# A change to a kernel

A Trainium2 kernel in raw Bass. Each change is traced through the code before it is run; then its result is given, and at the end why.

## The inputs

From the reference program:

~~~python
D_MODEL = 2048
BATCH = 1
SEQ = 512
DEPTH = 1
N_META = 16
RMS_EPS = 1e-6
HEAD_DIM = 128
ATT_Q_HEADS = 8
ATT_KV_HEADS = 2
ATT_GROUP = ATT_Q_HEADS // ATT_KV_HEADS
WINDOW = 128
ATT_BLOCK = 128
ROPE_THETA = 500000.0
ROPE_DIM = HEAD_DIM // 4
HGRN_HEADS = 8
HGRN_DK = 128
HGRN_DV = 128
HGRN_CHUNK = 64
ATT_WIDTH = ATT_Q_HEADS * HEAD_DIM
HGRN_WIDTH = HGRN_HEADS * HGRN_DV
MIX_WIDTH = ATT_WIDTH + HGRN_WIDTH
Q_COLS = ATT_Q_HEADS * HEAD_DIM
KV_COLS = ATT_KV_HEADS * HEAD_DIM
HK = HGRN_HEADS * HGRN_DK
HV = HGRN_HEADS * HGRN_DV
IN_SPLITS = [Q_COLS, KV_COLS, KV_COLS, HK, HK, HV, HV]
IN_COLS = sum(IN_SPLITS)
PEER_HEADS = 8
PEER_NKEYS = 128
PEER_N = PEER_NKEYS * PEER_NKEYS
PEER_DKEY = 256
PEER_DHALF = PEER_DKEY // 2
PEER_TOPK = 16
PEER_TOKEN_BLOCK = 128
kernel_name = "hymba_swa_sink_hgrn2_peer_block"
_drawn_inputs = setup_inputs
def setup_inputs(seed: int = 0) -> dict:
    key = jax.random.key(seed)
    ks = jax.random.split(key, 16)
    f32 = jnp.float32
    def nrm(k, shape, scale):
        return jax.random.normal(k, shape, f32) * scale
    return {
        "x": nrm(ks[0], (BATCH, SEQ, D_MODEL), 1.0),
        "meta_tokens": nrm(ks[1], (N_META, D_MODEL), 1.0),
        "hgrn_lb_logits": nrm(ks[2], (DEPTH + 1, HK), 0.5),
        "ln_mix_g": 1.0 + nrm(ks[3], (DEPTH, D_MODEL), 0.02),
        "w_in": nrm(ks[4], (DEPTH, D_MODEL, IN_COLS), D_MODEL ** -0.5),
        "q_norm_g": 1.0 + nrm(ks[5], (DEPTH, HEAD_DIM), 0.02),
        "k_norm_g": 1.0 + nrm(ks[6], (DEPTH, HEAD_DIM), 0.02),
        "attn_sinks": nrm(ks[7], (DEPTH, ATT_Q_HEADS), 0.5),
        "hgrn_norm_g": 1.0 + nrm(ks[8], (DEPTH, HV), 0.02),
        "w_out": nrm(ks[9], (DEPTH, MIX_WIDTH, D_MODEL), MIX_WIDTH ** -0.5),
        "ln_ffn_g": 1.0 + nrm(ks[10], (DEPTH, D_MODEL), 0.02),
        "peer_w_q": nrm(ks[11], (DEPTH, D_MODEL, PEER_HEADS * PEER_DKEY), D_MODEL ** -0.5),
        "peer_sub_keys": nrm(ks[12], (DEPTH, PEER_HEADS, 2, PEER_NKEYS, PEER_DHALF), PEER_DHALF ** -0.5),
        "peer_u": nrm(ks[13], (DEPTH, PEER_N, D_MODEL), D_MODEL ** -0.5),
        "peer_v": nrm(ks[14], (DEPTH, PEER_N, D_MODEL), 0.25),
    }
def setup_inputs(seed=0):
    import zlib
    import numpy as np
    out = dict(_drawn_inputs(seed))
    spreads = {}
    factors = {'ln_mix_g': 3.263,
     'q_norm_g': 8.0,
     'k_norm_g': 8.0,
     'attn_sinks': 8.0,
     'hgrn_norm_g': 13.053,
     'ln_ffn_g': 26.136}
    for name, (base, spread) in spreads.items():
        noise = np.random.default_rng([zlib.crc32(name.encode()), seed]).standard_normal(out[name].shape)
        drawn = base * np.exp(spread * noise) if base else spread * noise
        out[name] = __import__('jax').numpy.asarray(drawn.astype(out[name].dtype))
    for name, factor in factors.items():
        out[name] = (out[name] * factor).astype(out[name].dtype)
    return out
~~~

## The kernel

This version passes the check below. Parts that the changes do not touch are left out, as marked.

~~~python
import itertools
from contextlib import ExitStack
import numpy as np
import concourse.bass as bass
from concourse import mybir
ALU = mybir.AluOpType
ACT = mybir.ActivationFunctionType
AX = mybir.AxisListType
F32 = mybir.dt.float32
F32R = mybir.dt.float32r
U32 = mybir.dt.uint32
U8 = mybir.dt.uint8
P = 128
D = 2048
DC = D // P
T = 512
# ... lines 17 to 31 left out
PH, NK, TOPK = 8, 128, 16
PC = 512
KB = 1024
DENSE_TB = 3
TD = DENSE_TB * P
# ... lines 37 to 39 left out
        self.eng, self.sem, self.n, self.reg, self.per = eng, sem, 0, None, 0
# ... lines 41 to 67 left out
def norm_rows(nc, tag, tiles, gain, parts, ident, place, kb, first_loads=None, more_loads=None,
# ... lines 69 to 77 left out
    with ExitStack() as ctx:
        def sem(name):
            used.append(ctx.enter_context(nc.semaphore(f"{tag}_{name}")))
            return used[-1]
# ... lines 82 to 102 left out
        def _(act):
            act.wait_ge(chain, 1)
            for i, (rows, m, col, src) in enumerate(tiles):
# ... lines 106 to 109 left out
                act.activation(squares[0:m, :], rows, ACT.Square,
# ... lines 111 to 135 left out
        def empty(dve, i):
            rows, m, col, src = tiles[i]
            for g in range(groups):
# ... lines 139 to 142 left out
                dve.tensor_tensor(whole[:, k % 4, :, 0:m], banks[k % 4][:, :, 0:m],
                                  gain[:, 4 * g:4 * g + 4].unsqueeze(2).to_broadcast([P, 4, m]),
# ... lines 145 to 192 left out
    def __init__(self, nc, tag, place, kb, src, span=SPAN):
# ... lines 194 to 257 left out
def project(nc, stream, hn, nat, nat_meta, meta_row, turned, ident, spent):
    used = []
    with ExitStack() as ctx:
        def sem(name):
            used.append(ctx.enter_context(nc.semaphore(f"proj_{name}")))
            return used[-1]
# ... lines 264 to 357 left out
        def _(act):
# ... lines 359 to 379 left out
            def keep_meta(p):
                act.wait_ge(meta_turned, p - GATE_PIECE)
                act.copy(turned[:, pl(p * 4 - 4 * (NAT_PIECES + 1), 4), 0:M], turn_bank[:, :, :])\
# ... lines 383 to 407 left out
def pl(start, count):
    return bass.ds(start, count)
def attend(nc, place, kb, nat, nat_meta, turned_cols, mix, cst, load_keep, spent):
    pairs = GROUP * TB // 2
    qk = GROUP + 1
    with ExitStack() as ctx:
        def sem(name):
            return ctx.enter_context(nc.semaphore(f"att_{name}"))
# ... lines 416 to 449 left out
        def normed_rows(eng, link, g):
            here = rows[:, g]
            rstd = stat[:, g, 3, 0:TB * qk].rearrange("p (t h) -> p t h", h=qk)
            for tb in range(TB):
                eng.tensor_tensor(here[:, tb, 0:GROUP, :],
                                  nat[:, Q_PIECE + g, tb, :].rearrange("p (h d) -> p h d", d=HD),
                                  rstd[:, tb, 0:GROUP].unsqueeze(2).to_broadcast([P, GROUP, HD]),
                                  ALU.mult)
            link(eng.tensor_tensor(here[:, :, GROUP, :], nat[:, KV_PIECE, :, g * HD:(g + 1) * HD],
                                   rstd[:, :, GROUP:qk].to_broadcast([P, TB, HD]), ALU.mult))
            link(eng.tensor_tensor(here, here, cst["qk_gain"][:, :, :].unsqueeze(1)
                                   .to_broadcast([P, TB, qk, HD]), ALU.mult))
            rotate(eng, link, here[:, :, :, 0:HALF], here[:, :, :, HALF:ROPE],
                   rot[:, g, 0], rot[:, g, 1],
                   cst["cos"][:, :, :].unsqueeze(2).to_broadcast([P, TB, qk, HALF]),
                   cst["sin"][:, :, :].unsqueeze(2).to_broadcast([P, TB, qk, HALF]))
# ... lines 466 to 471 left out
        def _(pool):
            link = Count(pool, pool_chain).link
            for g in range(KVH):
# ... lines 475 to 478 left out
                link(pool.tensor_tensor(meta, nat_meta[:, KV_PIECE, g * HD:(g + 1) * HD],
                                        stat[0:M, g, 3, TB * qk:].to_broadcast([M, HD]), ALU.mult))
# ... lines 481 to 487 left out
            for j in range(2):
                gain = cst["hgrn_gain"][:, j * PC:(j + 1) * PC].unsqueeze(1).to_broadcast([P, TB, PC])
# ... lines 490 to 493 left out
        def _(act):
# ... lines 495 to 497 left out
            for g in range(KVH):
                act.activation(squares[:, :, 0:GROUP, :],
                               nat[:, Q_PIECE + g, :, :].rearrange("p t (h d) -> p t h d", d=HD),
                               ACT.Square)
                act.activation(squares[:, :, GROUP, :], nat[:, KV_PIECE, :, g * HD:(g + 1) * HD],
                               ACT.Square)
                act.activation(rows_meta[:, g, 1, :], nat_meta[:, KV_PIECE, g * HD:(g + 1) * HD],
                               ACT.Square).then_inc(squared, 1)
                root(g)
            act.activation(as_gates, output_gates, ACT.Sigmoid).then_inc(opened, 1)
            for g in range(KVH):
# ... lines 509 to 519 left out
                for s in range(pairs + 1):
                    if s < pairs:
# ... lines 522 to 525 left out
                        for u in range(2):
                            act.activation(probs[:, s % 2, u, :], logits[:, s % 2, u, :], ACT.Exp,
                                           bias=neg_top[:, s, u:u + 1],
                                           accum_out=den[:, s, u:u + 1])
                        act.activation(sink_exp[:, s, :], neg_top[:, s, :], ACT.Exp,
                                       bias=sinks[:, h:h + 1]).then_inc(exp_done, 1)
# ... lines 532 to 539 left out
        def _(dve):
# ... lines 541 to 558 left out
            for g in range(KVH):
# ... lines 560 to 565 left out
                link(dve.tensor_copy(sinks[:, :], cst["sinks"][:, pl(g * GROUP, GROUP)]))
                dve.tensor_copy(kT[:, 0:M], t_bank[:, 0, 0:M]).then_inc(key_out, 1)
                for s in range(pairs + 2):
                    if s < pairs:
                        h, a = where(s)
                        mask = cst["mask"][:, 1:2, :].to_broadcast([P, 2, KEYS]) if a \
# ... lines 572 to 588 left out
                    if s >= 2:
# ... lines 590 to 592 left out
                        dve.tensor_tensor(mix[:, 2 * a:2 * a + 2, pl(g * (GROUP * HD) + h * HD, HD)],
                                          o_bank[r % 2][:, :, :],
                                          inv[:, r, :].unsqueeze(2).to_broadcast([P, 2, HD]),
                                          ALU.mult).then_inc(out_free, 1)
        @block.tensor
        def _(pe):
            ident = cst["ident"]
            pe.sem_inc(out_done, 1)
            for g in range(KVH):
# ... lines 602 to 614 left out
                for s in range(pairs + 2):
# ... lines 616 to 646 left out
                    if s >= 2:
# ... lines 648 to 652 left out
                        value = pl(g * HD + KVH * HD, HD)
# ... lines 654 to 672 left out
def recur(nc, place, kb, nat, nat_meta, turned, mix, cst, stream):
    grams = LEVELS + 1
    with ExitStack() as ctx:
        def sem(name):
            return ctx.enter_context(nc.semaphore(f"rec_{name}"))
# ... lines 678 to 681 left out
        gaps = place("rec_gaps", [P, 2, T], F32, kb + 33)
# ... lines 683 to 697 left out
        apart, bounded = sem("apart"), sem("bounded")
# ... lines 699 to 711 left out
        def value(h, c):
            return nat[:, h // 4 + HI_PIECE, c, pl((h % 4) * HD, HD)]
# ... lines 714 to 720 left out
        def _(pool):
            pool.wait_ge(keys_ready, 1)
            pool.wait_ge(summed, 1)
            with pool.Fori(0, RH) as h:
                b_real = logs[:, h, M:L]
                def gap(l):
                    m = P >> (l + 1)
                    b, d = split(b_real, l), split(gaps[:, l % 2, :], l)
                    edge = b[:, :, 0, m - 1:m].to_broadcast([P, T // (2 * m), m])
# ... lines 730 to 738 left out
                gap(0)
                gap(1)
                pool.wait_ge(gram_done, grams * h + 1)
                pool.tensor_copy(k_now[:, :], keys[:, h, M:L]).then_inc(copied, 1)
                for l in range(2, LEVELS):
                    gap(l)
        @block.scalar
        def _(act):
            for counter in (decay_ready, edge_ready, out_copied):
                act.sem_inc(counter, 1)
            act.wait_ge(apart, 1)
            act.activation(lb[:, 0, :], diff[:, :], ACT.Sigmoid)
            act.activation(lb[:, 1, :], diff[:, :], ACT.Sigmoid, scale=-1.0).then_inc(bounded, 1)
            for part in HEAD_HALVES:
                act.activation(logs[:, part], gate[:, part], ACT.Sigmoid).then_inc(opened, 1)
            for part in HEAD_HALVES:
                act.activation(keys[:, part], gate[:, part], ACT.Sigmoid, scale=-1.0)\
# ... lines 756 to 761 left out
            def copy_out(h):
                act.wait_ge(out_done, h + 1)
                for tb in range(TB):
                    act.activation(squares[:, :], o_bank[:, tb, :], ACT.Square,
                                   accum_out=stat[:, 0, tb, pl(h - 1, 1)]).then_inc(squared, 1)
                    act.wait_ge(squared, (h - 1) * TB + (tb + 1))
                act.copy(mix[:, :, pl(h * HD + (QH - 1) * HD, HD)], o_bank[:, :, :])\
                    .then_inc(out_copied, 1)
            def head(h, first):
# ... lines 771 to 778 left out
                for l in range(LEVELS):
# ... lines 780 to 783 left out
                    act.activation(decays[:, b, :], gaps[:, b, :], ACT.Exp)\
# ... lines 785 to 799 left out
        def _(pe):
# ... lines 801 to 803 left out
            with pe.Fori(0, RH) as h:
                pe.wait_ge(copied, h + 1)
                pe.wait_ge(gram_out, grams * h + 1)
                for c in range(TB):
                    last = pe.matmul(g_bank[0][:, c, :], k_now[:, c * P:(c + 1) * P],
                                     query[:, h, pl(M + c * P, P)], start=True, stop=True)
                last.then_inc(gram_done, 1)
                for l in range(LEVELS):
# ... lines 812 to 826 left out
                    if l == 2:
# ... lines 828 to 831 left out
                        pe.matmul(u_bank[:, TB - 1, :], k_outT[0:M, TB - 1, :],
                                  nat_meta[:, h // 4 + HI_PIECE, pl((h % 4) * HD, HD)],
# ... lines 834 to 843 left out
        def _(dve):
            dve.sem_inc(gram_out, 1)
            dve.tensor_tensor(diff[:, :], cst["lb_logits"][:, 0, :], cst["lb_logits"][:, 1, :],
                              ALU.subtract).then_inc(apart, 1)
# ... lines 848 to 866 left out
            with dve.Fori(0, RH) as h:
# ... lines 868 to 870 left out
                dve.tensor_tensor(gap_out[:, M:L].rearrange("p (c t) -> p c t", t=P),
                                  by_chunk[:, :, P - 1:P].to_broadcast([P, TB, P]), by_chunk,
                                  ALU.subtract)
                dve.tensor_tensor(gap_out[:, 0:M], logs[:, h, M - 1:M].to_broadcast([P, M]),
# ... lines 875 to 885 left out
                def pick(l):
# ... lines 887 to 889 left out
                    dve.copy_predicated(
                        scores[:, :, :],
                        cst["level_mask"][:, l, :].unsqueeze(1).to_broadcast([P, TB, P]),
# ... lines 893 to 903 left out
                dve.tensor_tensor(scores[:, :, :], g_bank[0][:, :, :],
                                  cst["ident"][:, :].unsqueeze(1).to_broadcast([P, TB, P]),
# ... lines 906 to 936 left out
def mix_out(nc, stream, mix, mixT, h, x, cst):
    hi, lo = mixT
    with ExitStack() as ctx:
        def sem(name):
            return ctx.enter_context(nc.semaphore(f"out_{name}"))
# ... lines 942 to 993 left out
        def _(dve):
# ... lines 995 to 1000 left out
            with dve.Fori(0, OUT_PIECES) as p:
                for tb in range(TB):
# ... lines 1003 to 1006 left out
                    cols = h[:, tb, pl(p * PC, PC)]
# ... lines 1008 to 1012 left out
def route(nc, place, kb, stream, xT, picks, cst, plain_stored):
    with ExitStack() as ctx:
        def sem(name):
            return ctx.enter_context(nc.semaphore(f"route_{name}"))
        qT = place("route_qT", [P, 2, T], F32, kb)
        sc = place("route_scores", [P, 4, TB, NK], F32, kb + 4)
        rest = place("route_rest", [P, 2, TB, NK], F32, kb + 12)
        cand = place("route_cand", [P, TB, CANDS], F32, kb + 16)
        cand_rest = place("route_cand_rest", [P, TB, CANDS], F32, kb + 18)
        hot = place("route_hot", [P, 2, 2, TB, TOPK, TOPK], F32, kb + 20)
# ... lines 1023 to 1036 left out
        s_bank = [[ctx.enter_context(nc.psum_tensor(f"route_s{s}{k}", [P, TB, NK], F32))
# ... lines 1038 to 1049 left out
        def _(pool):
            def weigh(m, s):
                pool.wait_ge(places_met, m - 1)
                for c in range(2):
                    last = pool.tensor_tensor(
                        hot[:, s, c], hot[:, s, c],
                        idx_f[:, s, c].unsqueeze(2).to_broadcast([P, TB, TOPK, TOPK]), ALU.mult)
# ... lines 1057 to 1098 left out
        def _(act):
# ... lines 1100 to 1129 left out
            act.activation(picks[2][:, :, :], picks[2][:, :, :], ACT.Exp).then_inc(exp_done, 1)
        @block.vector
        def _(dve):
            count = Count(dve, chain)
            link = count.link
# ... lines 1135 to 1139 left out
                    cols = slice(8 * part, 8 * part + 8)
                    src = rows if part == 0 else rests
                    for r, v in zip(src, values):
                        last = dve.max(out=v[:, cols], in_=r)
                    link(last)
                    take_wait()
                    for r, v, p in zip(src, values, places):
                        last = dve.max_index(out=p[:, cols], in_max=v[:, cols], in_values=r)
                    if part == 0:
                        for r, t, v in zip(rows, rests, values):
                            last = dve.match_replace(out=t, in_to_replace=v[:, cols],
                                                     in_values=r, imm_value=-3.0e38)
                    link(last)
                    take_wait()
            def keep(m, s):
                dve.wait_ge(hot_done, m)
                for c in range(2):
                    last = dve.tensor_reduce(picks[c][:, :, pl(m * TOPK - TOPK, TOPK)], hot[:, s, c],
                                             AX.X, ALU.add)
                link(last)
            def head(m, s, first):
                dve.wait_ge(s_out, m * 2 + 2)
                both = [(c, tb) for c in range(2) for tb in range(TB)]
                top16([sc[:, 2 * s + c, tb, :] for c, tb in both],
                      [rest[:, c, tb, :] for c, tb in both],
                      [val[:, c, tb, :] for c, tb in both], [idx[:, c, tb, :] for c, tb in both])
                dve.sem_inc(scores_used, 1)
                dve.tensor_copy(idx_f[:, s], idx[:, :, :, :])
                for ranks, width, at in ((slice(0, WIDE), TOPK, 0),
                                         (slice(WIDE, TOPK), NARROW, WIDE * TOPK)):
                    rows = ranks.stop - ranks.start
                    last = dve.tensor_tensor(
                        cand[:, :, at:at + rows * width].rearrange("p b (i j) -> p b i j", j=width),
                        val[:, 0, :, ranks].unsqueeze(3).to_broadcast([P, TB, rows, width]),
                        val[:, 1, :, 0:width].unsqueeze(2).to_broadcast([P, TB, rows, width]),
                        ALU.add)
                link(last)
                tiles = range(TB)
                top16([cand[:, b, :] for b in tiles], [cand_rest[:, b, :] for b in tiles],
                      [best[:, b, :] for b in tiles], [pos[:, 0, b, :] for b in tiles])
                dve.tensor_copy(picks[2][:, :, pl(m * TOPK, TOPK)], best[:, :, :])
                dve.tensor_scalar(pos[:, 1], pos[:, 0], 4, None, ALU.logical_shift_right)
                dve.tensor_scalar(pos[:, 2], pos[:, 0], 2, None, ALU.logical_shift_right)
                dve.tensor_scalar(pos[:, 3], pos[:, 0], NARROW - 1, None, ALU.bitwise_and)
                link(dve.tensor_scalar(pos[:, 0], pos[:, 0], TOPK - NARROW, None, ALU.bitwise_and))
                link(dve.tensor_copy(quarterf[:, :, :, :], pos[:, :, :, :]))
                link(dve.scalar_tensor_tensor(pos_f[:, 0], quarterf[:, 2], -(WIDE * TOPK // NARROW - WIDE),
                                              quarterf[:, 1], ALU.add, ALU.max))
                link(dve.scalar_tensor_tensor(pos_f[:, 1], pos_f[:, 0], WIDE - 0.5, quarterf[:, 0],
                                              ALU.is_lt, ALU.mult))
                link(dve.tensor_tensor(pos_f[:, 1], pos_f[:, 1], quarterf[:, 3], ALU.add))
                if not (first and m == 0):
                    keep(m, 1 - s)
                for c in range(2):
                    last = dve.tensor_tensor(
                        hot[:, s, c].rearrange("p b n r -> p (b n) r"),
                        pos_f[:, c].rearrange("p b n -> p (b n)").unsqueeze(2)
                        .to_broadcast([P, TB * TOPK, TOPK]),
                        cst["iota"][:, 0:TOPK].unsqueeze(1).to_broadcast([P, TB * TOPK, TOPK]),
                        ALU.is_equal)
                last.then_inc(places_met, 1)
            dve.wait_ge(plain_stored, 16)
            head(0, 0, True)
            head(1, 1, True)
            with dve.Fori(1, PH // 2) as i:
                count.enter(i - 1, 2 * HEAD_LINKS)
                for s in range(2):
                    head(i * 2 + s, s, False)
                count.leave(PH // 2 - 1)
            gates = picks[2][:, :, :].rearrange("p b (h n) -> p b h n", n=TOPK)
            tops = total[:, 0]
            link(dve.tensor_copy(tops, gates[:, :, :, 0]))
            dve.tensor_tensor(gates, gates, tops.unsqueeze(3).to_broadcast([P, TB, PH, TOPK]),
                              ALU.subtract).then_inc(shifted, 1)
            keep(PH, 1)
            dve.wait_ge(exp_done, 1)
            link(dve.tensor_reduce(total[:, 1], gates, AX.X, ALU.add))
            link(dve.reciprocal(total[:, 1], total[:, 1]))
            dve.tensor_tensor(gates, gates, total[:, 1].unsqueeze(3)
                              .to_broadcast([P, TB, PH, TOPK]), ALU.mult)
# ... lines 1220 to 1226 stand in the diff
        def sem(name):
            return ctx.enter_context(nc.semaphore(f"table_{name}"))
# ... lines 1229 to 1234 stand in the diff
        block = ctx.enter_context(nc.Block())
        @block.sync
        def _(sp):
            sp.wait_ge(turned, 3)
            sp.wait_ge(picks_kept, 2)
            at_turned(sp)
            with sp.Fori(0, PARTS // 2) as q:
                for s in range(2):
                    sp.wait_ge(banks_out, q * (2 * slots_of_part) + (slots_of_part * (s + 1) + SLOTS))
                    sp.dma_start(table[q * 2 + s], stages[s][:]).then_inc(stored[s], 16)
        @block.tensor
        def _(pe):
            pe.sem_inc(banks_done, SLOTS)
            for k in range(3):
                for tb in range(TB):
                    last = pe.transpose(t_bank[k][:, tb, :], picks[k][:, tb, :], cst["ident"][:, :])
                last.then_inc(turned, 1)
# ... lines 1252 to 1257 stand in the diff
                                         start=True, stop=True)
                    last.then_inc(banks_done, 1)
        @block.vector
        def _(dve):
            last = TB - 1
            dve.scalar_tensor_tensor(sparse["experts"][:, :], picks[0][:, last, :], float(NK),
                                     picks[1][:, last, :], ALU.mult, ALU.add).then_inc(picks_kept, 1)
            dve.tensor_copy(sparse["gates"][:, :], picks[2][:, last, :]).then_inc(picks_kept, 1)
            for k in range(3):
                dve.wait_ge(turned, k + 1)
# ... lines 1268 to 1281 stand in the diff
                                                      picksT[:, 2, pl(start + j, 1)],
                                                      ALU.is_equal, ALU.mult)
                    gated_hot.then_inc(gated, 1)
# ... lines 1285 to 1290 stand in the diff
                with act.Fori(0, TABLE_TOKENS // run) as i:
                    for s in range(SLOTS):
                        act.wait_ge(banks_done, i * SLOTS + (slots_of_part * q + s + SLOTS + 1))
# ... lines 1294 to 1299 stand in the diff
STEPS_OF_MACRO = 8
CHUNKS = 2 * STEPS_OF_MACRO
TASKS = 2 * STEPS_OF_MACRO
FIRST_MIX = MACROS // 2
RAW_SLOTS, ROW_SLOTS, NOW = 4, 4, 4
SPLITS = (("v", 0), ("u", 2), ("u", 3), ("v", 1), ("u", 4), ("v", 2), ("v", 3), ("u", 5))
def experts(nc, place, h, xT, raw, loaded, loads, table, table_stored, out, sparse):
    xh, xl = xT
    load_u, load_v = loads
    with ExitStack() as ctx:
        def sem(name):
            return ctx.enter_context(nc.semaphore(f"exp_{name}"))
        uh = place("exp_uh", [P, 2, DC, P], F32R, 32)
        ul = place("exp_ul", [P, 2, DC, P], F32R, 48)
        vh = place("exp_vh", [P, 2, KEYS_OF_MACRO, PC], F32R, 128)
        vl = place("exp_vl", [P, 2, KEYS_OF_MACRO, PC], F32R, 144)
        ah = place("exp_ah", [P, KEYS_OF_MACRO, TD], F32R, 160)
        al = place("exp_al", [P, KEYS_OF_MACRO, TD], F32R, 166)
        gates = place("exp_gates", [P, 2, TD], F32, 192)
        act_f = place("exp_act", [P, 2, TD], F32, 195)
        rows = [place(f"exp_rows{s}", [P, HALF_D], F32, kb) for s, kb in enumerate((88, 92, 172, 200))]
        dots = place("exp_dots", [P, 2, P], F32, 199)
        weights = place("exp_weights", [P, P], F32, 204)
        now = place("exp_now", [P, 2, NOW], U32, 204.5)
        gates_in = [sem(f"gates_in{b}") for b in range(2)]
        high, low = sem("high"), sem("low")
        a_done, gelu_done, weighted, a_high, a_split = (sem("a_done"), sem("gelu_done"),
                                                        sem("weighted"), sem("a_high"), sem("a_split"))
        o_done, o_out, stored = sem("o_done"), sem("o_out"), sem("stored")
        now_ready, waited, task_done = sem("now_ready"), sem("waited"), sem("task_done")
        rows_in = [sem(f"rows_in{s}") for s in range(ROW_SLOTS)]
        dots_summed, dots_open, weights_ready = sem("dots_summed"), sem("dots_open"), sem("weights_ready")
        a_bank = [ctx.enter_context(nc.psum_tensor(f"exp_a{b}", [P, T], F32)) for b in range(2)]
        o_bank = [ctx.enter_context(nc.psum_tensor(f"exp_o{b}", [P, PC], F32)) for b in range(2 * DENSE_TB)]
        block = ctx.enter_context(nc.Block())
        units = DENSE_TB * (D // PC)
        def wait(eng, s, value):
            if not isinstance(value, int) or value > 0:
                eng.wait_ge(s, value)
        def is_last(m):
            return isinstance(m, int) and m == MACROS - 1
        def split_of(m, step):
            kind, which = SPLITS[step]
            return None if kind == "u" and which >= KEYS_OF_MACRO and is_last(m) else (kind, which)
        def chunk_of(m, step, half):
            return 2 * step + half - (2 if is_last(m) and step > KEYS_OF_MACRO else 0)
        def run(eng, macro, between=None):
            macro(0, "dot")
            with eng.Fori(1, FIRST_MIX) as m:
                macro(m, "dot")
            if between:
                between()
            with eng.Fori(FIRST_MIX, MACROS - 1) as m:
                macro(m, "mix")
            macro(MACROS - 1, "mix")
        def pick(m, kind, t):
            return m * (TASKS // 2) + (t // 2 - (P if kind == "mix" else 0))
        def part(tile, kind, which, half):
            if kind == "u":
                return tile[:, which % 2, half * (DC // 2):(half + 1) * (DC // 2), :]\
                    .rearrange("p c e -> p (c e)")
            return tile[:, which % 2, 2 * half:2 * half + 2, :].rearrange("p k d -> p (k d)")
        @block.sync
        def _(sp):
            def macro(m, kind):
                for step, half in itertools.product(range(STEPS_OF_MACRO), range(2)):
                    split = split_of(m, step)
                    if split is not None:
                        c = chunk_of(m, step, half)
                        sp.wait_ge(low, m * CHUNKS + (c + 1))
                        kind_of, which = split
                        if kind_of == "u":
                            load_u(sp, m * KEYS_OF_MACRO + which, half, c % RAW_SLOTS)
                        else:
                            load_v(sp, m, which, half, c % RAW_SLOTS)
                    if half == 0 and 1 <= step <= KEYS_OF_MACRO:
                        key = step - 1
                        wait(sp, weighted, m * KEYS_OF_MACRO + (key - 1))
                        sp.dma_start(gates[:, key % 2, :].rearrange("p (q t) -> p q t", q=PARTS),
                                     table[:, :, m * KEYS_OF_MACRO + key, :].rearrange("q j t -> j q t"))\
# ... lines 1380 to 1382 left out
            run(sp, macro)
            columns = out.rearrange("(b p) d -> p b d", p=P)
            for dc in range(D // PC):
                cols = slice(dc * PC, (dc + 1) * PC)
                sp.wait_ge(o_out, (MACROS - 1) * units + DENSE_TB * (dc + 1))
                sp.dma_start(columns[:, 0:DENSE_TB, cols], h[:, 0:DENSE_TB, cols]).then_inc(stored, 16)
            sp.wait_ge(task_done, MACROS * TASKS)
            sp.dma_start(out[TD:T, :], h[:, TB - 1, :]).then_inc(stored, 16)
            sp.wait_ge(stored, 16 * (D // PC + 1))
        @block.gpsimd
        def _(pool):
            def macro(m, kind):
                for t in range(TASKS):
                    slot, turn, place_now = t % ROW_SLOTS, t // (2 * NOW), t // 2 % NOW
                    if t % (2 * NOW) == 0:
                        pool.tensor_copy(now[:, turn, :],
                                         sparse["experts"][:, pl(pick(m, kind, t), NOW)]).then_inc(now_ready, 1)
# ... lines 1400 to 1402 left out
                    pool.indirect_dma_start(
                        rows[slot][:, :], None, sparse["u" if kind == "dot" else "v"],
                        bass.IndirectOffsetOnAxis(ap=now[:, turn, place_now:place_now + 1], axis=0),
                        element_offset=t % 2 * (NK * NK * HALF_D)).then_inc(rows_in[slot], 16)
            run(pool, macro)
        @block.tensor
        def _(pe):
            def u_step(m, key):
# ... lines 1411 to 1413 left out
                bank = a_bank[b][:, 0:TD].rearrange("p (b t) -> p b t", t=P)
# ... lines 1415 to 1450 left out
            run(pe, macro)
        @block.scalar
        def _(act):
# ... lines 1454 to 1466 left out
            def macro(m, kind):
                for step in range(STEPS_OF_MACRO):
# ... lines 1469 to 1471 left out
                    if after_u:
                        act.wait_ge(a_done, done)
                        wait(act, a_split, done - 2)
                        act.activation(act_f[:, key % 2, :], a_bank[key % 2][:, 0:TD], ACT.Gelu_apprx_tanh)\
# ... lines 1476 to 1490 left out
            run(act, macro, between)
        @block.vector
        def _(dve):
# ... lines 1494 to 1503 left out
            def task(m, kind, t):
                slot, half = t % ROW_SLOTS, t % 2
                dve.wait_ge(rows_in[slot], 16 * (m * (TASKS // ROW_SLOTS) + (t // ROW_SLOTS + 1)))
                if kind == "dot":
                    done = dve.scalar_tensor_tensor(rows[slot][:, :], rows[slot][:, :], 1.0,
                                                    sparse["x"][:, half, :], ALU.mult, ALU.mult,
                                                    accum_out=dots[:, half, pl(pick(m, kind, t), 1)])
                else:
                    sums = h[:, TB - 1, half * HALF_D:(half + 1) * HALF_D]
                    dve.wait_ge(task_done, m * TASKS + (t - 1))
                    done = dve.scalar_tensor_tensor(sums, rows[slot][:, :],
                                                    weights[:, pl(pick(m, kind, t), 1)], sums,
# ... lines 1516 to 1545 left out
            def between():
# ... lines 1547 to 1550 left out
                dve.tensor_tensor(weights[:, :], weights[:, :], sparse["gates"][:, :], ALU.mult)\
# ... lines 1552 to 1555 left out
            dve.wait_ge(sparse["x_in"], 16)
            run(dve, macro, between)
            add_out(MACROS - 1, D // PC - 1)
def shape_constants():
# ... lines 1560 to 1568 left out
    return {
        "iota": np.broadcast_to(np.arange(P, dtype=np.float32), (P, P)),
# ... lines 1571 to 1582 left out
def build(nc, a, out):
    place = Place(nc)
# ... lines 1585 to 1599 left out
    plain_table = nc.dram_tensor("plain_rows_table", [P, D], F32, kind="Internal").ap()
    w_q = Stream(nc, "w_q", place, 32, a["w_q"], QSPAN)
    picks = [place(f"picks{k}", [P, TB, P], F32, 182 + 2 * k) for k in range(3)]
    picksT = place("picksT", [P, 3, T], F32, 200)
    stages = [place(f"table_stage{i}", [P, NK, TABLE_TOKENS], F32, kb) for i, kb in enumerate((32, 128))]
    hot = place("table_hot", [P, SLOTS, 2, SLOT_TOKENS, NK], F32, 160)
    raw = place("exp_raw", [P, RAW_SLOTS, HALF_D], F32, 176)
    raw_in = [nc.alloc_semaphore(f"exp_raw_in{n}") for n in range(RAW_SLOTS)]
    sub_keys = place("sub_keys", [P, HC, NK], F32, 128)
    table = nc.dram_tensor("gate_table", [PARTS, NK, NK, TABLE_TOKENS], F32, kind="Internal").ap()
    sparse = {
        "experts": place("sparse_experts", [P, P], U32, 198),
        "gates": place("sparse_gates", [P, P], F32, 198.5),
        "x": place("sparse_x", [P, 2, HALF_D], F32, 120),
        "x_in": nc.alloc_semaphore("sparse_x_in"),
        "u": a["u_rows"].rearrange("s e d -> (s e) d"),
        "v": a["v_rows"].rearrange("s e d -> (s e) d"),
    }
    gain_in, plain_ready, plain_stored = (nc.alloc_semaphore(name) for name in
                                          ("gain_row_in", "plain_ready", "plain_stored"))
    cst, kb = {}, 193.0
    early, late = [], []
    for name, shape, dtype in CONSTANTS:
        cst[name] = place(f"c_{name}", shape, dtype, kb)
        kb += -(-int(np.prod(shape[1:])) * mybir.dt.size(dtype) // 4) * 4 / KB
        src = a[name].partition_broadcast(P) if name in ROWS else a[name]
        (early if name in ("ident", "ln_mix") else late).append((cst[name], src))
    late.append((mask_wide, a["level_mask"]))
    cst["level_mask"] = place("c_level_mask", [P, LEVELS, P], U8, kb)
    assert kb + LEVELS * P / KB < 207.8, kb
    meta_row = place("meta_row", [M, PC], F32, kb + 1)
    assert kb + 1 + PC / KB * 4 < 207.8, kb
    cst["sub_keys"] = sub_keys
    cst["keep"] = place("c_keep", [P, L], F32, 95.75)
    early_in, late_in = nc.alloc_semaphore("early_consts"), nc.alloc_semaphore("late_consts")
    keep_in = nc.alloc_semaphore("keep_in")
    keys_loaded = nc.alloc_semaphore("sub_keys_loaded")
    def load_early(sp):
        for dst, src in early:
            sp.dma_start(dst[:], src).then_inc(early_in, 16)
    def load_late(sp):
        w_in.load_start(sp)
        for dst, src in late:
            sp.dma_start(dst[:], src).then_inc(late_in, 16)
    def narrow_mask(dve):
        dve.wait_ge(late_in, 16 * len(late))
        dve.tensor_copy(cst["level_mask"][:], mask_wide[:])
    def load_keep(sp):
        sp.dma_start(cst["keep"][:], a["keep"].partition_broadcast(P)).then_inc(keep_in, 16)
        sp.wait_ge(keep_in, 16)
    def load_keys(sp):
        sp.dma_start(gain_row[:], a["ln_ffn_row"].partition_broadcast(P)).then_inc(gain_in, 16)
        w_q.load_start(sp)
        sp.dma_start(sub_keys[:], a["sub_keys"]).then_inc(keys_loaded, 16)
        sp.wait_ge(keys_loaded, 16)
        sp.wait_ge(plain_ready, 1)
        sp.dma_start(plain_table, plain_rows[:]).then_inc(plain_stored, 16)
    def plain(pool, scaled, n, scaled_rows):
        pool.wait_ge(gain_in, 16)
        pool.wait_ge(scaled, n)
        pool.tensor_tensor(plain_rows[:], scaled_rows, gain_row[:], ALU.mult).then_inc(plain_ready, 1)
    rows = [(x_rows[:, tb, :], P, M + tb * P, a["x"][tb * P:(tb + 1) * P, :]) for tb in range(TB)]
    spent = norm_rows(nc, "mixnorm", [(meta_rows[:, :], M, 0, a["meta"])] + rows, cst["ln_mix"], hn,
              cst["ident"], place, 138, load_early, load_late, (early_in, 16 * len(early)), narrow_mask,
              w_in)
    spent = project(nc, w_in, hn, nat, nat_meta, meta_row, turned, cst["ident"], spent)
    attend(nc, place, 33, nat, nat_meta, turned, mix, cst, load_keep, spent)
    recur(nc, place, 32, nat, nat_meta, turned, mix, cst, w_out)
    mix_out(nc, w_out, mix, mixT, h, a["x"], cst)
    norm_rows(nc, "ffnnorm", [(h[:, tb, :], P, tb * P, None) for tb in range(TB)], cst["ln_ffn"],
              xT, cst["ident"], place, 144, None, load_keys, stream=w_q, by_block=True, plain=plain)
    route(nc, place, 136, w_q, xT, picks, cst, plain_stored)
    def load_u(sp, key, half, slot):
        sp.dma_start(raw[:, slot, :], a["u"][key, :, half * HALF_D:(half + 1) * HALF_D])\
            .then_inc(raw_in[slot], 16)
    def load_v(sp, m, dc, pair, slot):
        sp.dma_start(raw[:, slot, :], a["v"][m, dc, pair]).then_inc(raw_in[slot], 16)
    def load_first_experts(sp):
        for n in range(RAW_SLOTS):
            load_u(sp, n // 2, n % 2, n)
# ... lines 1680 to 1686 stand in the diff
    ("cos", [P, TB, HALF], F32), ("sin", [P, TB, HALF], F32),
    ("meta_cos", [M, HALF], F32), ("meta_sin", [M, HALF], F32),
    ("mask", [P, 2, KEYS], F32), ("qk_gain", [P, GROUP + 1, HD], F32),
    ("sinks", [P, QH], F32),
    ("lb_logits", [P, 2, RH], F32), ("hgrn_gain", [P, RH * HD], F32),
]
ROWS = ("iota", "qk_gain", "sinks", "keep", "hgrn_gain")
def turn_rows(w, pieces, cols):
    return w.reshape(DC, P, pieces, cols).transpose(2, 1, 0, 3)
def kernel(**inputs):
    import concourse.bacc as bacc
    from concourse.bass_utils import run_bass_kernel_spmd
    i = {name: np.asarray(value) for name, value in inputs.items()}
    shapes = shape_constants()
    q_gain, k_gain = i["q_norm_g"][0], i["k_norm_g"][0]
    arrays = {
        **shapes,
        "iota": shapes["iota"][0],
        "keep": shapes["keep"][0],
        "x": i["x"][0],
        "meta": i["meta_tokens"],
        "ln_mix": i["ln_mix_g"][0].reshape(DC, P).T,
        "ln_ffn": i["ln_ffn_g"][0].reshape(DC, P).T,
        "ln_ffn_row": i["ln_ffn_g"][0],
        "qk_gain": np.stack([q_gain] * GROUP + [k_gain]),
        "sinks": i["attn_sinks"][0],
        "lb_logits": i["hgrn_lb_logits"].reshape(2, RH, P).transpose(2, 0, 1),
        "hgrn_gain": i["hgrn_norm_g"][0],
        "w_in": turn_rows(i["w_in"][0], PIECES, PC)[ORDER],
        "w_out": turn_rows(i["w_out"][0], OUT_PIECES, PC),
        "w_q": turn_rows(i["peer_w_q"][0], PH, 2 * P),
        "sub_keys": i["peer_sub_keys"][0].reshape(HC, NK, P).transpose(2, 0, 1),
        "u": i["peer_u"][0].reshape(NK, NK, DC, P).transpose(0, 3, 2, 1).reshape(NK, P, D),
        "u_rows": i["peer_u"][0].reshape(NK * NK, 2, HALF_D).transpose(1, 0, 2),
        "v": i["peer_v"][0].reshape(MACROS, 2, 2, NK, D // PC, PC).transpose(0, 4, 1, 3, 2, 5)
        .reshape(MACROS, D // PC, 2, NK, 2 * PC),
        "v_rows": i["peer_v"][0].reshape(NK * NK, 2, HALF_D).transpose(1, 0, 2),
    }
    arrays = {f"in_{name}": np.ascontiguousarray(value) for name, value in arrays.items()}
    nc = bacc.Bacc("TRN2", target_bir_lowering=False, num_devices=1)
    aps = {name[3:]: nc.dram_tensor(name, value.shape, mybir.dt.from_np(value.dtype),
                                    kind="ExternalInput").ap() for name, value in arrays.items()}
    out = nc.dram_tensor("out_dram", [T, D], F32, kind="ExternalOutput").ap()
    build(nc, aps, out)
    result = run_bass_kernel_spmd(nc, [arrays], core_ids=[0])
    return result.results[0]["out_dram"].reshape(1, T, D)
~~~

## The check

Each version is built for the chip and then run in the instruction-level simulator with its race detector on. The run must end, and the outputs must be finite and agree with the reference within bounds. A version can fail by a data race, a semaphore race, a deadlock, NaN or inf, wrong values, a read of memory that it has not written, or a refusal by the build. The simulator fills memory that was never written with NaN and refuses most reads of bytes that still belong to an earlier tile.

## Change 1, to the kernel above

~~~diff
--- before.py
+++ after.py
@@ -1220,7 +1220,7 @@
 SLOTS, SLOT_TOKENS = 4, 4
 TABLE_TOKENS = 64
 PARTS = TD // TABLE_TOKENS
-def gate_table(nc, stages, stored, hot, picks, picksT, table, cst, at_turned, sparse):
+def gate_table(nc, place, stages, stored, hot, picks, picksT, table, cst, at_turned, sparse):
     run = SLOTS * SLOT_TOKENS
     slots_of_part = TABLE_TOKENS // SLOT_TOKENS
     with ExitStack() as ctx:
@@ -1229,6 +1229,9 @@
         turned, turned_out = sem("turned"), sem("turned_out")
         gated, picks_kept = sem("gated"), sem("picks_kept")
         banks_done, banks_out = sem("banks_done"), sem("banks_out")
+        apart, matched = sem("apart"), sem("matched")
+        minus = place("table_minus", [P, TD + SLOTS * SLOT_TOKENS], F32, 206)
+        gaps = place("table_gaps", [P, 2, SLOT_TOKENS, NK], F32, 88)
         t_bank = [ctx.enter_context(nc.psum_tensor(f"table_t{b}", [P, TB, P], F32)) for b in range(3)]
         banks = [ctx.enter_context(nc.psum_tensor(f"table_b{b}", [P, SLOT_TOKENS, NK], F32))
                  for b in range(SLOTS)]
@@ -1252,6 +1255,8 @@
             with pe.Fori(0, TD // run) as i:
                 for s in range(SLOTS):
                     pe.wait_ge(gated, i * SLOTS + (s + 1))
+                    if s % 2:
+                        pe.wait_ge(matched, i * (SLOTS // 2) + (s // 2 + 1))
                     pe.wait_ge(banks_out, i * SLOTS + (s + 1))
                     for j in range(SLOT_TOKENS):
                         last = pe.matmul(banks[s][:, j, :], hot[:, s, 1, j, :], hot[:, s, 0, j, :],
@@ -1268,14 +1273,16 @@
                 dve.tensor_copy(picksT[:, k, :], t_bank[k][:, :, :].rearrange("p b t -> p (b t)"))\
                     .then_inc(turned_out, 1)
             dve.wait_ge(turned_out, 3)
+            dve.tensor_scalar(minus[:, :], picksT[:, 0, 0:TD + run], -1.0, None, ALU.mult).then_inc(apart, 1)
             with dve.Fori(0, TD // run) as i:
                 for s in range(SLOTS):
                     dve.wait_ge(banks_done, i * SLOTS + (s + 1))
                     start = i * run + s * SLOT_TOKENS
-                    dve.tensor_tensor(hot[:, s, 0],
-                                      cst["iota"][:, :].unsqueeze(1).to_broadcast([P, SLOT_TOKENS, NK]),
-                                      picksT[:, 0, pl(start, SLOT_TOKENS)].unsqueeze(2)
-                                      .to_broadcast([P, SLOT_TOKENS, NK]), ALU.is_equal)
+                    if s % 2 == 0:
+                        dve.tensor_tensor(hot[:, s, 0],
+                                          cst["iota"][:, :].unsqueeze(1).to_broadcast([P, SLOT_TOKENS, NK]),
+                                          picksT[:, 0, pl(start, SLOT_TOKENS)].unsqueeze(2)
+                                          .to_broadcast([P, SLOT_TOKENS, NK]), ALU.is_equal)
                     for j in range(SLOT_TOKENS):
                         gated_hot = dve.tensor_scalar(hot[:, s, 1, j, :], cst["iota"][:, :],
                                                       picksT[:, 1, pl(start + j, 1)],
@@ -1285,6 +1292,18 @@
         @block.scalar
         def _(act):
             act.sem_inc(banks_out, SLOTS)
+            def match(s, start, count):
+                gap = gaps[:, s // 2]
+                for j in range(SLOT_TOKENS):
+                    last = act.activation(gap[:, j, :], cst["iota"][:, :], ACT.Square,
+                                          bias=minus[:, pl(start + s * SLOT_TOKENS + j, 1)])
+                last.then_inc(apart, 1)
+                act.wait_ge(apart, count + 1)
+                act.activation(hot[:, s, 0], gap[:, :, :], ACT.Relu, bias=1.0, scale=-1.0)\
+                    .then_inc(matched, 1)
+            act.wait_ge(apart, 1)
+            for s in range(1, SLOTS, 2):
+                match(s, 0, s // 2 + 1)
             for q in range(PARTS):
                 if q >= 2:
                     act.wait_ge(stored[q % 2], 16 * (q // 2))
@@ -1294,6 +1313,9 @@
                         act.copy(stages[q % 2][:, :, pl(i * run + s * SLOT_TOKENS, SLOT_TOKENS)],
                                  banks[s][:, :, :].rearrange("p t i -> p i t"))\
                             .then_inc(banks_out, 1)
+                        if s % 2:
+                            rounds = TABLE_TOKENS // run * q + 1
+                            match(s, i * run + rounds * run, i * 2 + (2 * rounds + s // 2 + 1))
 HALF_D = D // 2
 KEYS_OF_MACRO = 4
 MACROS = NK // KEYS_OF_MACRO
@@ -1680,7 +1702,7 @@
         sp.dma_start(sparse["x"][:, :, :].rearrange("p s d -> p (s d)"), plain_table)\
             .then_inc(sparse["x_in"], 16)
     stored = [nc.alloc_semaphore(f"table_stored{i}") for i in range(2)]
-    gate_table(nc, stages, stored, hot, picks, picksT, table, cst, load_first_experts, sparse)
+    gate_table(nc, place, stages, stored, hot, picks, picksT, table, cst, load_first_experts, sparse)
     experts(nc, place, h, xT, raw, raw_in, (load_u, load_v), table, stored, out, sparse)
 CONSTANTS = [
     ("ident", [P, P], F32), ("iota", [P, P], F32), ("ln_mix", [P, DC], F32), ("ln_ffn", [P, DC], F32),
~~~

### Trace

**Step 1. Hunks.**
1. `gate_table` gains the argument `place`.
2. New semaphores `apart` and `matched`. New SBUF tiles are `minus` [P, 400] F32 at 206 and `gaps` [P, 2, 4, 128] F32 at 88.
3. PE adds, for odd `s`, a wait on `matched`.
4. DVE writes `minus` with an increment of `apart`. It now writes `hot[:, s, 0]` for even `s` only.
5. ACT gets `match` (four Squares into `gaps`, one Relu into `hot[:, s, 0]`) and a prologue for s = 1, 3.
6. ACT calls `match` after the copy of each odd slot, for the next round.
7. The call site passes `place`.

**Step 2. Does `minus` fit, and on whose bytes?** `TD` = 384 and `run` = 16, so 400 words = 1600 bytes. It starts at 206·1024 = 210944 and ends at 212544, or 207.5625 KiB. The code asserts its own tiles below 207.8, which is 212787 bytes, so 243 bytes remain. `picksT` is 3·512·4 = 6144 bytes from 200, ending exactly at 206. `sparse_experts` and `sparse_gates` occupy 198 to 199. `ident` and `iota` are the first two constants, at 193 to 194. `meta_row` lies beyond the constants and may reach past 206, but only `project` receives it, and that is long finished. `exp_weights` and `exp_now` belong to the later function. No overlap with live data is visible.

**Step 3. Who owns 88 to 92 during this function?** `gaps` is 2·4·128·4 = 4096 bytes. The stages take 32 to 64 and 128 to 160 (128·64·4 = 32 KiB each). `hot` takes 160 to 176, `raw` 176 to 192, and `sparse_x` 120 to 128. The placements of `h` and `xT` are left out. However, `exp_rows0` is placed at 88 and filled by `indirect_dma_start` from the first task of `experts`, while `h` and `xT` are in use there. Those bytes therefore carry nothing from `gate_table` into `experts`. Inside `gate_table`, no printed line reads `xT` or `h`, and `load_first_experts` writes `raw` and `sparse["x"]` only. `gaps` is safe against both sides.

**Step 4. Is the first read of `minus` ordered, and is all of it written?** DVE waits `turned_out` at 3, so all of `picksT` is in place. Then it writes `minus[:, :]` from `picksT[:, 0, 0:400]`; 400 is under T = 512 and all 512 columns were copied. The increment rides on the writing instruction. ACT does `act.wait_ge(apart, 1)` before the first Square. ACT's own increments of `apart` come after that wait in its program, so only DVE can meet it.

**Step 5. The count on `apart`.** Prologue, s = 1: count = 1, the Squares raise 1 to 2, wait 2. For s = 3: count = 2, raised to 3, wait 3. Let g = 4q + i. In the loop, count = 2i + 2(4q+1) + s//2 + 1 = 2(g+1) + s//2 + 1.
- g = 0, s = 1: count 3, raised to 4, wait 4. For s = 3: 4, raised to 5, wait 5.
- q = 2, i = 1, g = 9, s = 1: before it 1 + 2·10 = 21; count = 2 + 18 + 0 + 1 = 21, wait 22.
- g = 23, s = 3: count = 6 + 42 + 2 = 50; before it 1 + 48 + 1 = 50, wait 51.

Every value is exact. Could another increment meet one of them? DVE's single one is already observed, so each wait needs ACT's own last Square. The four Squares complete in order since the ScalarE queue is strict FIFO, and only the fourth increments. The real read-after-write into Relu is covered by this semaphore.

**Step 6. `matched` against PE.** Relu raises it to 1 and 2 in the prologue. PE at i = 0 needs 1 for s = 1 and 2 for s = 3. At i = 10 it needs 21 and 22; after g = 9's matches it holds 22. At i = 23 it needs 47 and 48; g = 22's matches bring it to 2 + 46 = 48. The last two matches leave 50 and nobody waits. PE still waits `gated` for the half `hot[:, s, 1]`, which DVE writes for all slots.

**Step 7. Are the tokens right?** `start` = 16i + 16(4q+1) = 16(g+1), and the bias column is start + 4s + j. For round 1, slot 1, j = 0, that is 20; DVE's second operand uses `start + j` = 16 + 4 = 20. The last overrun is 384 + 12 + 3 = 399, inside 400. Those extra results reach `hot` only and no matmul reads them.

**Step 8. Can Relu overwrite `hot[:, s, 0]` while PE reads it?** Before the copy, ACT waits `banks_done` at 4i + (16q + s + 5) = 4g + s + 5. PE began with `sem_inc(banks_done, 4)` and has made 4g + s + 1 further increments once slot s of round g is done, the last on the matmul itself. Match for g+1 follows that wait, so the reads are over. DVE never touches half 0 of odd slots any more, so there is no second writer. For even slots, DVE's old wait of 4i + s + 1 stands.

**Step 9. Reuse of `gaps` across rounds.** Squares for round g+1 overwrite the half that Relu for round g read. The wait on `banks_done` for (g, s) needs PE's matmul, and PE waited on `matched` from exactly that Relu. That chain orders the write after the read, beyond FIFO order.

**Step 10. Deadlock?** Round 0 needs DVE's `minus`, which depends on PE's transposes only. ACT's prologue waits on no stage. At q = 2 ACT waits `stored[0]` at 16; the SP store for q = 0 needs 16 + 4 copies counted in `banks_out`, all issued earlier. The matches for the next round were issued before that wait. At s = 1, PE waits for a match made after copy (g−1, 1), which needs only PE's earlier work. No cycle forms.

**Step 11. Values.** ACTIVATE computes func(scale·in + bias). Square gives (iota − pick)², integers below 2^14. Relu(1 − gap) is 1 at equality, 0 at distance 1, and 0 farther out. The Trainium skill lists Square and Relu with a budget of 1 ulp and counts relu among the filler present in every set; its filler list does not name Square, but a missing set would be loaded by the compiler. A 1-ulp miss would still be harmless.

**Step 12. Operands.** The bias is a [P, 1] F32 slice at a register offset. The printed ACT code already addresses `accum_out` by `pl(h - 1, 1)`, and DVE takes such a scalar. `bias=1.0` is a nonzero constant; the engine takes immediates, yet how the builder supplies 1.0 is not printed. Relu reads and writes 512 elements in SBUF with matching [P, 4, 128] shapes. Chained sums such as `start + s * SLOT_TOKENS + j` resemble the old `start + j`.

**Step 13. The trailing matches.** The last Relu writes `hot[:, 3, 0]` at 172 to 174, where `exp_rows2` comes next. No semaphore covers it. In `route`, the last DVE multiply on `gates` also carries no increment, and PE reads `picks[2]` in the following block, so the block end must order such work. `hot` and `gaps` rely on the same boundary.

**Step 14. Weighing.** No count, range or hazard broke. The riskiest new access is Relu writing `hot[:, s, 0]` against PE's reads, closed by `act.wait_ge(banks_done, i * SLOTS + (slots_of_part * q + s + SLOTS + 1))`. What remains is the unseen handling of `bias=1.0` and `Place`'s own limits. The forecast is a pass.

Verdict before the run: it passes the check (chance of passing: 87 in 100).

### Result

The version passed the check. It also gave the right result on a Trainium2 chip.

## Why change 1 passed

A near version read memory that it had not written, or went out of bounds:

~~~text
RuntimeError: Attempt to read data for sbuf tensor x_low_68 (id: 25) accessed memory that's potentially conflicting with
  - table_gaps_6662 (line 61, 
~~~

From that version to this one:

~~~diff
--- before.py
+++ after.py
@@ -1232,5 +1232,5 @@
         apart, matched = sem("apart"), sem("matched")
         minus = place("table_minus", [P, TD + SLOTS * SLOT_TOKENS], F32, 206)
-        gaps = place("table_gaps", [P, 2, SLOT_TOKENS, NK], F32, 96)
+        gaps = place("table_gaps", [P, 2, SLOT_TOKENS, NK], F32, 88)
         t_bank = [ctx.enter_context(nc.psum_tensor(f"table_t{b}", [P, TB, P], F32)) for b in range(3)]
         banks = [ctx.enter_context(nc.psum_tensor(f"table_b{b}", [P, SLOT_TOKENS, NK], F32))
~~~

The easiest break was the place of the new scratch tile. `gaps` is 2·4·128·4 = 4096 bytes per partition, and every `match` squares into it while operands for `experts` are already held in SBUF. The deciding line is `gaps = place("table_gaps", [P, 2, SLOT_TOKENS, NK], F32, 88)`, which puts it in 88 to 92 KiB.

The near version differs only in that number. At 96 the tile covers 96 to 100 KiB, and its message says a read of `x_low_68` met memory conflicting with `table_gaps_6662`. The reader is likely the matmul code of `experts`, which takes `xh, xl = xT`. The place of `x_low` is left out, but the message fixes the overlap.

That `experts` needs nothing older in 88 to 92 follows from its own tiles: `exp_rows0` sits at 88 and is filled from the first tasks, while `h` and `xT` are still needed. The rule comes from the check's statement and the message: scratch may not lie on bytes that are still to be read through an older tile.

Order holds too. The next Relu into `hot[:, s, 0]` follows ACT's `banks_done` wait for the same slot, and PE reads an odd slot only after its `matched` wait.

The trace in hindsight. The forecast was right. Step 3 decided it: it sized `gaps` at 4096 bytes and used `exp_rows0` at 88 as evidence that those bytes carry nothing from `gate_table` into `experts`. Recounted, the `apart` waits of 4, 5, 22 and 51, the `matched` needs of 47 and 48 with a final 50, the last column 399 and the end at 212544 bytes all hold. No step breaks the forecast, but Step 10 words one count loosely: the 20 on `banks_out` is 16 copies plus ACT's opening `sem_inc` of 4, not 20 copies.

Step 3 did not have the places of `h` and `xT`, which are left out; the pass supports its conclusion that 88 to 92 carries nothing from `gate_table` into `experts`. Step 12's doubt over `bias=1.0` and Step 14's over the limits of `Place` are settled: both were accepted. Step 13 rested on the block end ordering the trailing matches, which the printed code does not show; the run raised no race.

To carry over. When a change places a scratch tile at a hand-picked SBUF address, compute its byte range and check it against every tile still to be read later, including operands the current function never touches; a later tile placed there while those operands are live is good evidence that they do not need that range.
